# A change to a kernel

A Trainium2 kernel in raw Bass. Each change is traced through the code before it is run; then its result is given, and at the end why.

## The inputs

From the reference program:

~~~python
D_MODEL = 1024
BATCH = 1
SEQ = 256
DEPTH = 2
D_FF = 2816
GDN_HEADS = 8
GDN_DK = 128
GDN_DV = 128
CONV_K = 4
CHUNK = 64
MLA_HEADS = 8
Q_LORA = 384
KV_LORA = 256
QK_NOPE = 128
QK_ROPE = 64
V_HEAD = 128
ROPE_THETA = 10000.0
Q_BLOCK = 128
EPS = 1e-6
N_MOD = 9
GDN_QK = GDN_HEADS * GDN_DK
GDN_V = GDN_HEADS * GDN_DV
GDN_CONV_C = 2 * GDN_QK + GDN_V
MLA_QK = QK_NOPE + QK_ROPE
IN_SIZES = (GDN_CONV_C, GDN_V, GDN_HEADS, GDN_HEADS, Q_LORA, KV_LORA, QK_ROPE, D_MODEL, D_MODEL)
N_IN = GDN_CONV_C + GDN_V + 2 * GDN_HEADS + Q_LORA + KV_LORA + QK_ROPE + 2 * D_MODEL
MEM_LEN = 256
RMS_EPS = 1e-6
NEG_INF = -1e30
FOX_HEAD_DIM = 64
FOX_HEADS = (D_MODEL // 2) // FOX_HEAD_DIM
DIFF_QK_DIM = 64
DIFF_V_DIM = 2 * DIFF_QK_DIM
DIFF_HEADS = (D_MODEL // 2) // DIFF_V_DIM
ATTN_IN_WIDTH = 3 * FOX_HEADS * FOX_HEAD_DIM + FOX_HEADS + DIFF_HEADS * (4 * DIFF_QK_DIM + DIFF_V_DIM)
MLSTM_HEADS = 4
MLSTM_V_DIM = D_MODEL // MLSTM_HEADS
MLSTM_QK_DIM = MLSTM_V_DIM // 2
def setup_inputs(seed=0):
    out = dict(first_inputs(seed))
    for name, value in second_inputs(seed + 1).items():
        if name != "x":
            out[name + "_2"] = value
    return out
def setup_inputs(seed=0):
    import zlib
    import numpy as np
    out = dict(_drawn_inputs(seed))
    spreads = {}
    factors = {'mla_q_lat_gain': 7.07,
     'mla_kv_lat_gain': 3.098,
     'mla_q_norm': 7.186,
     'mla_k_norm': 7.267,
     'mix_norm_2': 4.035,
     'xattn_norm_2': 8.0,
     'mem_norm_2': 8.0,
     'ffn_norm_2': 4.45,
     'diff_lq2_2': 4.779,
     'diff_lk2_2': 8.0,
     'diff_subln_2': 7.915,
     'mlstm_b_i_2': 8.0,
     'mlstm_head_norm_2': 8.0,
     'ffn_conv_b_2': 4.237,
     'final_norm_2': 2.812}
    for name, (base, spread) in spreads.items():
        noise = np.random.default_rng([zlib.crc32(name.encode()), seed]).standard_normal(out[name].shape)
        drawn = base * np.exp(spread * noise) if base else spread * noise
        out[name] = __import__('jax').numpy.asarray(drawn.astype(out[name].dtype))
    for name, factor in factors.items():
        out[name] = (out[name] * factor).astype(out[name].dtype)
    return out
~~~

## The kernel

This version passes the check below. Parts that the changes do not touch are left out, as marked.

~~~python
from contextlib import ExitStack
import math
import numpy as np
import concourse.bass as bass
from concourse import mybir
F32 = mybir.dt.float32
I32 = mybir.dt.int32
ALU = mybir.AluOpType
ACT = mybir.ActivationFunctionType
AXX = mybir.AxisListType.X
P = 128
T = 256
# ... lines 13 to 16 left out
NF = DFF // P
# ... lines 18 to 29 left out
MIX_FILL = dict(keys=28, queries=16, decay0=41, ti0=4, level01=10, level02=10, level03=2, level04=2, level05=2,
# ... lines 31 to 36 left out
FILL_START = dict(fox=6, mlstm=4)
# ... lines 38 to 67 left out
_C1 = dict(ada_b=72, norm_ffn1=8, norm_mix=8, norm_ffn2=8, conv=96, a_neg=1, dt=1, out_gain=1,
           q_lat_gain=3, kv_lat_gain=2, qn_nope=1, qn_rope=1, kn_nope=1, kn_rope=1)
_C2 = dict(mix=8, xattn=8, mem=8, ffn=8, cw=3 * 44, cb=44)
_CS = dict(c=8, fox_bf=1, subln=1, mconv=32, b_i=1, b_f=1, head=8, final=8,
           lq1=64, lk1=64, lq2=64, lk2=64)
_CK = dict(ones=128, ident=128, cmask=512, bmask=512, upper=128, levels=7 * 128, rot=128, half=256,
# ... lines 74 to 96 left out
EVENTS = ("slab_used", "bank_free", "products_for_dve", "products_for_act", "operands_of_dve", "operands_of_act",
# ... lines 98 to 106 left out
def build(nc, wstream, astream, crow, xT, memT, pos, par1, par2, pars, const, outT):
    ctx = ExitStack()
    with ctx:
# ... lines 110 to 128 left out
        std = sb("std", [P, T])
# ... lines 130 to 134 left out
        arena = sb("arena", [P, 26200])
        psum = ctx.enter_context(nc.psum_tensor("psum", [P, 8, 512], F32))
# ... lines 137 to 139 left out
        ones, ident, upper, rot = K("ones"), K("ident"), K("upper"), K("rot")
# ... lines 141 to 149 left out
        def S(name, j=0):
            a = CS[name][0] + j
            return psm[:, a:a + 1]
        def area(at, *shape):
            n = int(np.prod(shape))
            v = arena[:, at:at + n]
            if len(shape) == 1:
                return v
            names = "abcd"[:len(shape)]
            kw = {m: s for m, s in zip(names, shape)}
            return v.rearrange(f"p ({' '.join(names)}) -> p {' '.join(names)}", **kw)
# ... lines 161 to 175 left out
        TMP = 14336
# ... lines 177 to 190 left out
        eg = area(TMP + 11264, 4, P)
        raw = area(8192, RAWS, 2, T + 3)
        rows4 = [area(TMP + 7168, 4, 2 * T), sq[:].rearrange("p (j a) t -> p j (a t)", a=2)]
        sql = area(TMP + 6144, 5, T)
        stdq, msq, stdk, msk = (area(TMP + 7424 + T * n, T) for n in range(4))
        sp, beta = area(TMP + 8448, T), area(TMP + 8448 + T, T)
        go = area(TMP + 9216, 8, T)
        kn, qn, qr = area(2048, 8, T), area(4096, 8, T), area(0, 4, T)
        qg = area(1024, 4, T)
        ksq = area(TMP + 6144, 8, T)
        vm = area(6144, 2, 1024)
        krs = area(TMP, 8, T)
        ms8 = area(TMP, 8, T)
        rs8 = area(TMP + 2048, 8, T)
        sq4 = area(TMP + 4096, 4, T)
        kr = area(TMP + 5120, T)
        LB = area(TMP + 6144, 2, 2, 2, T)
# ... lines 208 to 214 stand in the diff
        memx = area(TMP + 9216, KD, T)
        h2 = aring[:, 0:2].rearrange("p a (b t) -> p (a b) t", t=T)
        og = area(4096, 8, T)
        xv = area(8192, 2, 1024)
        memg = area(12288, KD, T)
        sqm = area(TMP, KD, T)
        stdm, msm = area(TMP + 2048, T), area(TMP + 2048 + T, T)
        xq, xk = area(4096, 8, T), area(TMP + 4096, 8, T)
        xvm = area(2048, 2, 1024)
        GC, BC, NEG_EG = 0, 16, 32
        MX, NM, SM, RC = 64, 72, 80, 88
        FC, EM = 96, 112
        LAM = 128
        RT = 132
        SUBLN = 134
        FIRST = 136
        RQ, MQ, GAINS = 144, 160, 176
        BLOCKS = (slice(0, 64), slice(64, P))
        def blocks_of(b, rows):
            return psum[rows, b].rearrange("p (u t) -> p u t", t=64)
# ... lines 235 to 237 left out
        bank_free = sem("bank_free")
        products_for_dve = sem("products_for_dve")
# ... lines 240 to 244 left out
        sems = dict(operands_of_act=operands_of_act, functions_for_dve=functions_for_dve, operands_of_dve=operands_of_dve, inputs_for_act=inputs_for_act)
# ... lines 246 to 274 left out
        decays_ready = sem("decays_ready")
        decays_out = sem("decays_out")
        rows_free = sem("rows_free")
        rows_in = sem("rows_in")
        inputs_in = sem("inputs_in")
        mem_in = sem("mem_in")
        y_out = sem("y_out")
        fills_ready = sem("fills_ready")
        arena_free = sem("arena_free")
        result_ready = sem("result_ready")
        def col(at, b, n=1):
            return small[:, at + b:at + b + n]
        def heads_plan(kind):
            u = []
            if kind == "mla":
                for i in range(MH):
                    u.append(dict(maps=[([qn[:, i], qg[:, i // 2]], [kn[:, i], krs[:, i]])],
                                  v=[[vm[:, t, i * P:(i + 1) * P]] for t in range(2)], out=[qn[:, i]],
# ... lines 293 to 305 stand in the diff
                for i in range(LH):
                    u.append(dict(maps=[([qa[:, i]], [qa[:, 4 + i]])],
                                  v=[[xv[:, t, i * 256 + j * P:i * 256 + (j + 1) * P] for j in range(2)]
                                     for t in range(2)], out=[h[:, 2 * i], h[:, 2 * i + 1]],
                                  causal=True, kind=kind, start=True, stop=True))
            if kind == "mem":
                for i in range(XH):
                    u.append(dict(maps=[([xq[:, 2 * i], xq[:, 2 * i + 1]], [xk[:, 2 * i], xk[:, 2 * i + 1]])],
                                  v=[[xvm[:, t, i * 256 + j * P:i * 256 + (j + 1) * P] for j in range(2)]
                                     for t in range(2)], out=[h[:, 2 * i], h[:, 2 * i + 1]],
                                  causal=False, kind=kind, start=True, stop=True))
            return u
        def width(kind, t):
            return T if kind == "mem" or t else P
        def score_bank(kind, i):
            return i if kind == "mem" else i % 2 * 2
        def value_bank(kind, j):
            if kind == "fox":
                return 6 + j // 2 % 2
            if kind == "diff":
                return 6 if j < DH - 1 else 7
            return 6 + j % 2
        def memory_bank(kind, job):
            return 7 if kind == "diff" or job == 0 else 1 + 2 * (job % 2)
        first_down = [layer * SLABS_1 + n for layer in range(DEPTH) for n in (22, SLABS_1 - 11)]
        first_down += [DEPTH * SLABS_1 + (layer + 1) * (SLABS_2 // 2) - 11 for layer in range(DEPTH)]
        quarter_sums = dict(M1=(0, 0), M2=(0, 2), M6=(0, 1), M5=(2, 0), M7=(2, 1), M3=(1, 0), M4=(3, 0))
        up_banks = dict(M1=(0, 0), M2=(0, 2), M6=(0, 1), M5=(1, 1), M7=(1, 2), M3=(1, 0), M4=(0, 3))
        quick_up = [SLABS_1 - 33, SLABS_1, 2 * SLABS_1 - 33]
        block = ctx.enter_context(nc.Block())
        @block.sync
        def _(sp):
            sp.dma_start(x[:], xT).then_inc(x_in, 16)
            sp.dma_start(condb[:], crow.broadcast_to((P, D))).then_inc(cond_in, 16)
            sp.dma_start(ones, const[:, 0:P]).then_inc(norm_inputs_in, 16)
            for k in range(EARLY):
                for b in (k, KD + k):
                    sp.dma_start(ada_head[b], astream[b]).then_inc(head_landed[b], 16)
                if k == 0:
                    sp.dma_start(p1[:], par1.rearrange("l p n -> p l n")).then_inc(gains_in, 16)
                if k < RING:
                    sp.dma_start(ring[:, k], wstream[k]).then_inc(landed[k], 16)
                else:
                    sp.dma_start(early_slabs[:, k - RING], wstream[k]).then_inc(early_landed[k - RING], 16)
            b = HEAD + AHEAD
            for i in range(EARLY, SLABS):
                if i == EARLY + 1:
                    for dst, src in ((kst[:, P:], const[:, P:]), (posi, pos.broadcast_to((P, T))), (psm[:], pars),
                                     (p2[:], par2.rearrange("l p n -> p l n"))):
                        sp.dma_start(dst, src).then_inc(inputs_in, 16)
# ... lines 356 to 409 left out
        def _(pe):
# ... lines 411 to 476 left out
            def block_products(slot, new, bank, rhs, sums_ready):
                for name, (bk, c) in up_banks.items():
                    if name == "M6":
                        sums_ready()
                    for m in range(4):
                        x1, x2, t = rhs(2 * m), rhs(2 * m + 1), up_tokens[:, m]
                        w, v = dict(M1=(tile_at(slot, m), x1[:, 0:P]),
# ... lines 484 to 557 left out
            def quick_pairs(rhs, event):
# ... lines 559 to 561 left out
                for s in range(1, NF):
# ... lines 563 to 580 left out
                    else:
                        for name, (bk, c) in up_banks.items():
# ... lines 583 to 587 left out
                            for m in range(4):
                                x1, x2, t = rhs(2 * m), rhs(2 * m + 1), up_tokens[:, m]
                                w, v = dict(M1=(tile_at(slot, m), x1[:, 0:P]),
# ... lines 591 to 614 left out
            def down():
                first = at[0]
                rounds = first_down.index(first)
                units = [(p, m) for p in range(KD // 2) for m in range(NF // 2)]
                for j in range(11):
# ... lines 620 to 628 left out
                    mine = units[4 * j:4 * j + 4]
                    for p in sorted({p for p, m in mine}):
# ... lines 631 to 633 left out
                        for name, (bk, c) in quarter_sums.items():
                            need = dict(M6=2, M5=2, M7=2, M3=3).get(name, 0)
# ... lines 636 to 638 left out
                            for u, (q, m) in enumerate(mine):
# ... lines 640 to 643 left out
                                w, v = dict(M1=(tile_at(slot, u), x1[:, 0:P]),
# ... lines 645 to 652 left out
                                if m == NF // 2 - 1 and name in ("M6", "M7", "M3", "M4"):
                                    mm.then_inc(products_for_dve, 1)
# ... lines 655 to 668 left out
            def token_roots():
                pe.wait_ge(operands_of_dve, cnt.next("operands_of_dve"))
                for t in range(2):
                    mm = pe.transpose(psum[:, 5, t * P:(t + 1) * P], std[:, t * P:(t + 1) * P], ident)
                mm.then_inc(products_for_dve, 1)
            def memory_filler():
# ... lines 675 to 677 left out
                def fill(kind, tiles):
# ... lines 679 to 694 left out
                    if kind == "fox" and done[0] == FILL_START["fox"] + sum(FILL_FOX):
                        pe.wait_ge(memory_moved, base + done[0] // TPS)
                return fill
            def sum_heads(n512, src, first=0):
                for b in range(n512):
                    mm = pe.matmul(psum[:, first + b], lhsT=ones, rhs=src[:, 2 * b:2 * b + 2].rearrange("p a t -> p (a t)"),
                                   start=True, stop=True)
                mm.then_inc(products_for_act, 1)
            def halved():
# ... lines 704 to 717 left out
                def late():
                    assert done[0] == 2 * TPS
                    pe.wait_ge(operands_of_dve, cnt.next("operands_of_dve"))
                    for f in range(2 * TPS):
                        n, k = f // 4, 4 + f % 4
                        if f % TPS == 0:
                            slab_wait(at[0])
                        mm = pe.matmul(psum[:, n // 2, n % 2 * T:(n % 2 + 1) * T],
                                       lhsT=tile_at(at[0] % RING, f % TPS), rhs=h[:, k], start=False,
                                       stop=k == KD - 1, skip_group_check=True)
                        if f % TPS == 7:
                            mm.then_inc(products_for_dve, 1)
                        if f % TPS == TPS - 1:
                            mm.then_inc(slab_used, 1)
                            at[0] += 1
                    cnt.seen["bank_free"] += 4
                return early, late
            def attention(kind, fill=None, tiles=(), ahead={}, behind={}):
                units = heads_plan(kind)
                n = len(units)
# ... lines 738 to 748 stand in the diff
                                                   lhsT=qs[a][:, t * P:(t + 1) * P], rhs=ks[a][:, 0:w],
                                                   start=a == 0, stop=a == len(qs) - 1)
                        mm.then_inc(products_for_dve, 1)
                    if fill:
                        fill(kind, tiles[i])
                    if 0 <= i - 1 < n:
                        u = units[i - 1]
                        pe.wait_ge(operands_of_dve, cnt.next("operands_of_dve", 2 if kind == "mem" and i == n else 1))
                        for t in range(2):
                            for k in range(2):
                                if u["causal"] and k > t:
                                    continue
                                m = (i - 1) // 2 if kind == "mem" else 0
                                mm = pe.transpose(psum[:, 4 + (i - 1) % 2, k * T + t * P:k * T + (t + 1) * P],
                                                  LB[:, (i - 1) % 2, m, t, k * P:(k + 1) * P], ident)
                        mm.then_inc(products_for_act, 1)
                    if 0 <= i - 2 < n:
                        u = units[i - 2]
                        j = i - 2
                        pe.wait_ge(operands_of_act, cnt.next("operands_of_act"))
                        if kind == "mem" and j == n - 1:
                            pe.wait_ge(operands_of_dve, cnt.next("operands_of_dve"))
                        for d in range(len(u["v"][0])):
                            bk = value_bank(kind, j)
                            out = psum[:, bk, d * T:(d + 1) * T]
                            pe.matmul(out, lhsT=u["v"][0][d], rhs=PT[:, j % 2, 0], start=u["start"],
                                      stop=False, skip_group_check=True)
                            c = P if u["causal"] else 0
                            mm = pe.matmul(out[:, c:T], lhsT=u["v"][1][d], rhs=PT[:, j % 2, 1, c:T],
                                           start=False, stop=u["stop"], skip_group_check=True)
                        if u["out"]:
                            mm.then_inc(products_for_dve, 1)
                    if i in behind:
                        behind[i]()
                if kind != "diff":
# ... lines 784 to 825 left out
            def decay_columns():
                pe.wait_ge(operands_of_dve, cnt.next("operands_of_dve"))
                for a in range(4):
                    mm = pe.transpose(psum[:, 5, a * P:(a + 1) * P], ba[:, a // 2, a % 2 * P:(a % 2 + 1) * P], ident)
                mm.then_inc(products_for_dve, 1)
# ... lines 831 to 833 left out
            def keys_by_keys(g):
# ... lines 835 to 839 left out
                mm.then_inc(products_for_dve, 1)
            def inverse(g, fill):
                def square_products(bank, lhs, rhs, blocks=(0, 1), signals=(products_for_act, products_for_dve), **flags):
                    for u in range(8):
                        for r in blocks:
                            rows = BLOCKS[r]
                            mm = pe.matmul(psum[rows, bank + r, 64 * u:64 * u + 64], lhsT=lhs(rows, u), rhs=rhs(rows, u),
# ... lines 847 to 849 left out
                def own(v):
                    return lambda rows, u: v[rows, u, rows]
                def unit(rows, u):
                    return ident[rows, rows]
                opens = dict(start=lambda u: u == 0, stop=lambda u: False)
                adds = dict(start=lambda u: False, stop=lambda u: False)
                alone = dict(start=lambda u: True, stop=lambda u: True)
# ... lines 857 to 863 left out
                mm.then_inc(products_for_dve, 1)
                for u in range(8):
                    for r, rows in enumerate(BLOCKS):
                        pe.matmul(psum[rows, 4 + r, 64 * u:64 * u + 64], lhsT=unit(rows, u), rhs=TTI[rows, u, rows],
                                  start=u == 0, stop=False, skip_group_check=True)
                fill(f"ti{g}")
                for s in range(1, 6):
# ... lines 871 to 877 left out
                    square_products(4, own(XB), own(TTI), signals=(products_for_act, products_for_act if s < 5 else products_for_dve), **adds)
# ... lines 879 to 885 left out
            def last_block():
# ... lines 887 to 892 left out
                mm.then_inc(products_for_dve, 1)
            def delta_rule(layer, fill):
                fill("keys")
# ... lines 896 to 900 left out
                for g in range(2):
# ... lines 902 to 905 left out
                    for u in range(8):
                        j, c = u // 2, u % 2
                        pe.transpose(psum[:, u // 4, u % 4 * P:(u % 4 + 1) * P],
                                     qkv[:, 16 + 4 * g + j, c * P:(c + 1) * P], ident)
                    for j in range(4):
                        mm = pe.transpose(psum[:, 2, j * P:(j + 1) * P], qkv[:, 8 + 4 * g + j, 0:P], ident)
# ... lines 912 to 918 left out
                    mm.then_inc(products_for_dve, 1)
# ... lines 920 to 924 left out
                    mm.then_inc(products_for_dve, 1)
# ... lines 926 to 930 left out
                    mm.then_inc(products_for_dve, 1)
# ... lines 932 to 936 left out
                    mm.then_inc(products_for_dve, 1)
# ... lines 938 to 945 left out
                    mm.then_inc(products_for_dve, 1)
            def mla(layer, fill):
# ... lines 948 to 956 left out
                pe.matmul(psum[:, 4, 0:T], lhsT=rot, rhs=kr, start=True, stop=True).then_inc(products_for_dve, 1)
# ... lines 958 to 978 left out
                mm.then_inc(products_for_dve, 1)
# ... lines 980 to 991 left out
            def cross(layer):
                linear(8, KD, lambda k: h2[:, k], event="operands_of_dve", after={1: norm})
                attention("mem")
# ... lines 995 to 1024 left out
            for t in range(2):
                mm = pe.transpose(psum[:, 5, t * P:(t + 1) * P], fr[:, 0, t * P:(t + 1) * P], ident)
            mm.then_inc(products_for_dve, 1)
            fresh()
            fill = memory_filler()
            fill("fox", FILL_START["fox"])
            pe.wait_ge(operands_of_dve, cnt.next("operands_of_dve"))
            attention("fox", fill, FILL_FOX)
# ... lines 1033 to 1045 left out
            for t in range(2):
                mm = pe.transpose(psum[:, 5, t * P:(t + 1) * P], fr[:, 1, t * P:(t + 1) * P], ident)
            mm.then_inc(products_for_dve, 1)
# ... lines 1049 to 1067 left out
        def _(act):
# ... lines 1069 to 1072 left out
            def norm(kt, shift=None, dst=None, squared=False, std=std[:]):
# ... lines 1074 to 1079 left out
                E(std, psum[:, 7, 0:T], ACT.Ln, bias=epsc[:, 0:1], scale=1.0 / (kt * P)).then_inc(functions_for_dve, 1)
                act.drain()
                E(std, std, ACT.Exp, scale=-0.5).then_inc(functions_for_dve, 1)
# ... lines 1083 to 1115 left out
            def memory_gain(layer):
                a = C2["mem"][0]
# ... lines 1118 to 1163 left out
            def mixer(layer):
# ... lines 1165 to 1222 left out
                move("keys")
# ... lines 1224 to 1226 left out
                for g in range(2):
# ... lines 1228 to 1234 left out
                    def take(dst, bank, rows):
                        act.wait_ge(products_for_act, cnt.next("products_for_act"))
                        E(dst, blocks_of(bank, rows), ACT.Identity).then_inc(operands_of_act, 1)
# ... lines 1238 to 1262 left out
                act.wait_ge(inputs_for_act, cnt.next("inputs_for_act"))
                E(sq[:], qn, ACT.Square).then_inc(functions_for_dve, 1)
                move("rotation")
                log_and_exp()
                act.wait_ge(products_for_act, cnt.next("products_for_act"))
                E(small[:, RQ:RQ + 16], psum[:, 3, 0:16], ACT.Ln, bias=epsc[:, 0:1], scale=1.0 / 192
                  ).then_inc(functions_for_dve, 1)
                act.drain()
                E(small[:, RQ:RQ + 16], small[:, RQ:RQ + 16], ACT.Exp, scale=-0.5).then_inc(functions_for_dve, 1)
                move("query_root")
                attention("mla")
                cnt.seen["slab_used"] = base + 77
            def attention(kind, evacuate=None, tiles=()):
                units = heads_plan(kind)
                n = len(units)
                for i in range(n + 2):
                    if i < n:
                        b = i % 2
                        act.wait_ge(inputs_for_act, cnt.next("inputs_for_act"))
                        for m in range(len(units[i]["maps"])):
                            for t in range(2):
                                dst = src = LB[:, b, m, t, 0:width(kind, t)]
                                last = E(dst, src, ACT.Exp, bias=col(NM, b * 4 + m * 2 + t),
                                         **({} if kind == "mlstm" else
                                            dict(accum_out=col(SM, b * 4 + m * 2 + t))))
                        if kind == "mlstm":
                            last = E(col(EM, b * 2, 2), col(EM, b * 2, 2), ACT.Exp)
                        last.then_inc(functions_for_dve, 1)
                    if evacuate:
                        evacuate(kind, tiles[i])
                    if 0 <= i - 1 < n:
                        act.wait_ge(products_for_act, cnt.next("products_for_act"))
                        bp = (i - 1) % 2
                        E(PT[:, bp, 0], psum[:, 4 + bp, 0:T], ACT.Identity)
                        E(PT[:, bp, 1, P:T], psum[:, 4 + bp, T + P:2 * T], ACT.Identity).then_inc(operands_of_act, 1)
            def memory_attention():
                def weights(i):
                    act.wait_ge(inputs_for_act, cnt.next("inputs_for_act"))
                    for t in range(2):
                        c = 4 * (i % 2) + 2 * (i // 2) + t
                        last = E(LB[:, i % 2, i // 2, t], psum[:, i, t * T:(t + 1) * T], ACT.Exp, bias=col(NM, c),
                                 scale=XSCALE, accum_out=col(SM, c))
                    last.then_inc(functions_for_dve, 1)
# ... lines 1306 to 1351 left out
            norm(KD, std=stdm)
# ... lines 1353 to 1358 left out
            evacuate("fox", FILL_START["fox"])
            attention("fox", evacuate, FILL_FOX)
# ... lines 1361 to 1377 left out
        def _(dve):
# ... lines 1379 to 1385 left out
            def inverse_root(r=None, m=None, rr=None, events=1):
                r = std[:] if r is None else r
# ... lines 1388 to 1398 left out
            def root_of_mean(n, r=std[:], m=ms[:]):
# ... lines 1400 to 1403 left out
            def norm(src, kt, gain, dst, shifted=True):
                root_of_mean(kt * P)
                for k in range(kt):
                    STT(out=dst[:, k], in0=src[:, k], scalar=gain(k), in1=std[:], op0=ALU.mult,
                           op1=ALU.mult).then_inc(sems["inputs_for_act" if shifted else "operands_of_dve"], 1)
            def both(v, n=2):
                return v.unsqueeze(1).broadcast_to((v.shape[0], n, T))
# ... lines 1411 to 1417 left out
            def scale_memory():
                root_of_mean(KD * P, stdm, msm)
                TT(memx, memx, both(stdm, KD), ALU.mult).then_inc(inputs_for_act, 1)
            def token_roots():
                dve.wait_ge(products_for_dve, cnt.next("products_for_dve"))
# ... lines 1423 to 1434 left out
            def halves():
                for j in range(4):
                    if j % 2 == 0:
                        dve.wait_ge(products_for_dve, cnt.next("products_for_dve"))
# ... lines 1439 to 1473 left out
            def token_sums(src, dst, m, n):
                v = src[:, 2 * m:2 * m + 2 * n].rearrange("p (m j) (l t) -> p m j l t", j=2, l=2)
# ... lines 1476 to 1557 left out
            def down(gcol, turn=None, scaled_to=None, gain=None):
                def product():
                    dve.wait_ge(products_for_dve, cnt.next("products_for_dve"))
# ... lines 1561 to 1603 left out
            def early_inputs():
# ... lines 1605 to 1613 left out
                for k in range(KD):
# ... lines 1615 to 1620 left out
                    TT(h[:, k], x[:, k], std[:], ALU.mult)
# ... lines 1622 to 1626 left out
            def first_pair(dst):
                dve.wait_ge(slab_used, cnt.next("slab_used"))
                V.tensor_copy(small[:, FIRST:FIRST + 2], psum[:, 4:6, T])
                TT(dst[0], psum[:, 4, 0:T], std[:], ALU.mult)
                return TT(dst[1], psum[:, 5, 0:T], std[:], ALU.mult)
            def first_mixed():
                dve.wait_ge(slab_used, cnt.next("slab_used"))
                V.tensor_copy(col(FIRST, 0, 3)[:, 0:3:2], psum[:, 4:6, T])
                for a in range(2):
                    TT(ba[:, a], psum[:, 4, 0:T], std[:], ALU.mult)
                D()
                V.tensor_copy(col(FIRST, 1)[0:32], psum[32:64, 4, T:T + 1])
                TT(ba[0:32, 1], psum[32:64, 4, 0:T], std[32:64], ALU.mult)
                TT(lat[:, 0], psum[:, 5, 0:T], std[:], ALU.mult)
                for half in (slice(0, 64), slice(64, P)):
                    V.tensor_copy(col(FIRST, 3)[half], psum[64:P, 4, T:T + 1])
                    TT(lat[half, 5], psum[64:P, 4, 0:T], std[64:P], ALU.mult)
# ... lines 1644 to 1672 left out
            def unscaled(v, n):
                shift_column(v, n)
                return dict(scaled_to=v[:, :, 0:T], gain=lambda k: mulc[:, 8 * n + k:8 * n + k + 1])
# ... lines 1676 to 1693 left out
            def conv_taps(dst, src, taps):
                nt = len(taps)
                first = 4 - nt
                for a in range(2):
                    TS(dst[a], src[:, a, first:first + T], taps[0](a), None, ALU.mult)
                for j in range(1, nt):
                    D()
                    for a in range(2):
                        last = STT(out=dst[a], in0=src[:, a, first + j:first + j + T], scalar=taps[j](a),
                                   in1=dst[a], op0=ALU.mult, op1=ALU.add)
                return last
            def conv_layer(n, tap, dst, turn=None, root=None):
                for n0, _, b in jobs(2 * n, KD):
                    if root is None:
                        V.tensor_copy(cbuf[:, :, 3:3 + T], b).then_inc(bank_free, 1)
                    else:
                        TT(cbuf[:, :, 3:3 + T], b, both(root), ALU.mult).then_inc(bank_free, 1)
                    D()
                    conv_taps([dst[:, n0], dst[:, n0 + 1]], cbuf,
                                               [lambda a, j=j: tap(j, n0 + a) for j in range(4)]).then_inc(inputs_for_act, 1)
                    D()
                    if turn is not None:
                        ada_sums(turn + n0 // 2)
            def attention(kind, scale, evacuate=None, tiles=()):
                units = heads_plan(kind)
                n = len(units)
                def stage(i):
                    b = i % 2
                    nm = len(units[i]["maps"])
                    dve.wait_ge(products_for_dve, cnt.next("products_for_dve"))
                    for m in range(nm):
                        s = psum[:, score_bank(kind, i) + m].rearrange("p (a t) -> p a t", a=2)
                        dst = LB[:, b, m]
                        mask = (K("bmask") if kind == "diff" else K("cmask")).rearrange("p (a t) -> p a t", a=2)
                        for t in range(2):
                            w = width(kind, t)
                            d, k, z = dst[:, t, 0:w], mask[:, t, 0:w], s[:, t, 0:w]
                            if kind == "mlstm":
                                TT(d, k, sq[:, i, 0:w], ALU.add)
                            elif kind == "mla":
                                STT(out=d, in0=z, scalar=col(RQ, 8 * t + i), in1=k, op0=ALU.mult, op1=ALU.add)
                            else:
                                STT(out=d, in0=z, scalar=scale, in1=k, op0=ALU.mult, op1=ALU.add)
                        D()
                        if kind == "fox":
                            for t in range(2):
                                w = width(kind, t)
                                TT(dst[:, t, 0:w], dst[:, t, 0:w], sq[:, i, 0:w], ALU.subtract)
                            D()
                        for t in range(2):
                            V.tensor_reduce(col(MX, b * 4 + 2 * m + t, 1), dst[:, t, 0:width(kind, t)], AXX, ALU.max)
                    D()
                    w = 2 * nm
                    mx, nmx = col(MX, b * 4, w), col(NM, b * 4, w)
                    if kind == "fox":
# ... lines 1749 to 1759 left out
                def normalise(i):
                    b = i % 2
                    nm = len(units[i]["maps"])
                    dve.wait_ge(functions_for_dve, cnt.next("functions_for_dve"))
                    sm, rc = col(SM, b * 4, 2 * nm), col(RC, b * 4, 2 * nm)
                    if kind == "mlstm":
                        for t in range(2):
                            w = width(kind, t)
                            STT(out=LB[:, b, 0, t, 0:w], in0=psum[:, b * 2, t * T:t * T + w], scalar=scale,
                                in1=LB[:, b, 0, t, 0:w], op0=ALU.mult, op1=ALU.mult, accum_out=col(SM, b * 4 + t))
                        D()
                        TS(rc, sm, -1.0, None, ALU.mult)
                        D()
                        TT(rc, rc, sm, ALU.max)
                        D()
                        TT(rc, rc, col(EM, b * 2, 2), ALU.max)
                        D()
                        V.reciprocal(rc, rc)
                    else:
                        V.reciprocal(rc, sm)
                    D()
                    if kind == "diff":
                        TS(col(RC, b * 4 + 2, 2), col(RC, b * 4 + 2, 2), col(LAM, 2), None, ALU.mult)
                        D()
                        for t in range(2):
                            v = LB[:, b, 1, t, 0:width(kind, t)]
                            TS(v, v, col(RC, b * 4 + 2 + t), None, ALU.mult)
                        D()
                    for t in range(2):
                        r = col(RC, b * 4 + t)
                        w = width(kind, t)
                        v = LB[:, b, 0, t, 0:w]
                        if kind == "diff":
                            last = STT(out=v, in0=v, scalar=r, in1=LB[:, b, 1, t, 0:w], op0=ALU.mult, op1=ALU.subtract)
                        else:
                            last = TS(v, v, r, None, ALU.mult)
                    last.then_inc(operands_of_dve, 1)
                for i in range(n + 2):
                    if i < n:
                        stage(i)
                    if 0 <= i - 1 < n:
                        normalise(i - 1)
                    if 0 <= i - 2 < n and units[i - 2]["out"]:
                        j = i - 2
                        dve.wait_ge(products_for_dve, cnt.next("products_for_dve"))
                        bk = value_bank(kind, j)
                        for d, dst in enumerate(units[j]["out"]):
                            last = V.tensor_copy(dst, psum[:, bk, d * T:(d + 1) * T])
                    if evacuate:
                        evacuate(tiles[i])
                if kind != "diff":
                    last.then_inc(operands_of_dve, 1)
            def memory_attention():
                def cols_of(at, i):
                    return col(at, 4 * (i % 2) + 2 * (i // 2), 2)
                def maximum(i):
                    dve.wait_ge(products_for_dve, cnt.value("products_for_dve", i + 1))
# ... lines 1817 to 1819 left out
                def normalise(i):
# ... lines 1821 to 1823 left out
                    for t in range(2):
                        v = LB[:, i % 2, i // 2, t]
                        last = TS(v, v, col(RC, 4 * (i % 2) + 2 * (i // 2) + t), None, ALU.mult)
                    last.then_inc(operands_of_dve, 1)
                def output(i):
                    dve.wait_ge(products_for_dve, cnt.value("products_for_dve", XH + i + 1))
# ... lines 1830 to 1842 left out
                cnt.seen["products_for_dve"] += 2 * XH
            def scaled(dst, src, scalar, r):
                return STT(out=dst, in0=src, scalar=scalar, in1=r, op0=ALU.mult, op1=ALU.mult)
# ... lines 1846 to 1875 left out
            def mixer_inputs(layer):
# ... lines 1877 to 1911 left out
                dve.wait_ge(products_for_dve, cnt.next("products_for_dve"))
# ... lines 1913 to 1926 left out
            def delta_rule(layer):
                U8 = upper.unsqueeze(1).broadcast_to((P, 8, P))
                I8 = ident.unsqueeze(1).broadcast_to((P, 8, P))
# ... lines 1930 to 1935 left out
                def product():
                    dve.wait_ge(products_for_dve, cnt.next("products_for_dve"))
                convolve(layer, 8)
                for g in range(2):
# ... lines 1940 to 1964 left out
                    def take(dst, bank, rows):
                        product()
                        return V.tensor_copy(dst, blocks_of(bank, rows))
# ... lines 1968 to 2011 left out
            def mla(layer):
                base = layer * SLABS_1
                hv = [slice(0, 64), slice(64, 128)]
# ... lines 2015 to 2031 left out
                dve.wait_ge(products_for_dve, cnt.next("products_for_dve"))
                TT(kr, kr, cosT[:], ALU.mult)
                TT(std[:], psum[:, 4, 0:T], sinT[:], ALU.mult)
                D()
                TT(kr, kr, std[:], ALU.add)
# ... lines 2037 to 2065 left out
                dve.wait_ge(products_for_dve, cnt.next("products_for_dve"))
# ... lines 2067 to 2080 left out
            def cross(layer):
                root_of_mean(KD * P)
                for n0, n, b in jobs(8, KD):
                    TT(xq[:, n0:n0 + n], b, both(std[:]), ALU.mult).then_inc(bank_free, 1)
                memory_attention()
                residual(KD, None, scaled_to=h2, gain=lambda k: L2(layer, "ffn", k))
            def conv_ffn(layer):
# ... lines 2088 to 2101 left out
                for s in range(NF):
                    dve.wait_ge(slab_used, cnt.next("slab_used"))
                    if s in CONV_QUICK:
# ... lines 2105 to 2108 left out
                        TT(cbuf[:, :, 3:3 + T], quads[:, 8:12].rearrange("p (a u) t -> p a (u t)", a=2), both(std[:]),
                           ALU.mult)
                    else:
                        TT(cbuf[:, :, 3:3 + T], psum[:, s % 4].rearrange("p (a t) -> p a t", a=2), both(std[:]),
# ... lines 2113 to 2160 left out
            for layer in range(DEPTH):
# ... lines 2162 to 2184 left out
                for n0, n, b in jobs(8, KD):
                    v = gates[:, 8 + n0:8 + n0 + n]
                    TT(v, v, b, ALU.mult)
                    D()
                    TT(v, v, gates[:, n0:n0 + n], ALU.add).then_inc(bank_free, 1)
                    if n0 < 6:
                        ada_sums(base + SLABS_1 - 40 + n0 // 2)
                if layer == 1:
                    D().then_inc(arena_free, 1)
                    gains(layer, 1)
                    modulation(layer, 2)
                residual(KD, 32, turn=base + SLABS_1 - 37, **unscaled(bare, 2))
                norm(x, KD, lambda k: mulc[:, 16 + k:17 + k], h)
                quick_swiglu(base + SLABS_1 - 33, turn=base + SLABS_1 - 33)
                if layer == 0:
                    modulation(1, 0)
                    down(40, turn=base + SLABS_1 - 11, **unscaled(bare, 0))
                else:
# ... lines 2203 to 2209 stand in the diff
            D().then_inc(operands_of_dve, 1)
            for n0, n, b in jobs(17, KD):
# ... lines 2212 to 2222 stand in the diff
                    for g in range(4):
                        last = V.tensor_copy(parts[:, g], b[32 * g:32 * g + 32, 0])
                    last.then_inc(bank_free, 1)
                    D()
                    TT(parts[:, 0:2], parts[:, 0:2], parts[:, 2:4], ALU.add)
                    D()
                    TT(parts[:, 0], parts[:, 0], parts[:, 1], ALU.add)
                    D()
                    TT(fr[0:32, 0], parts[:, 0], std[0:32], ALU.mult)
                    D()
                    TS(fr[:, 0], fr[:, 0], S("fox_bf"), None, ALU.add)
                if n0 == 4:
                    square_memory()
                if n0 == 12:
                    scale_memory()
            D().then_inc(inputs_for_act, 1)
            token_roots()
            for n0, n, b in jobs(8, KD, first=1):
# ... lines 2241 to 2250 left out
                if n0 == 0:
# ... lines 2252 to 2254 left out
                    V.memset(std[:], 1.0)
# ... lines 2256 to 2259 left out
                if n0 == 2:
# ... lines 2261 to 2263 left out
                    V.tensor_tensor_scan(out=fr[:, 1], data0=std[:], data1=fr[:, 0], initial=0.0, op0=ALU.mult,
# ... lines 2265 to 2273 left out
            dve.wait_ge(products_for_dve, cnt.next("products_for_dve"))
# ... lines 2275 to 2278 left out
            attention("fox", 64.0 ** -0.5)
# ... lines 2280 to 2293 left out
            conv_layer(4, lambda j, n: S("mconv", 8 * j + n), qkv, root=std[:])
            for n0, n, b in ((n0 + 8, n, b) for n0, n, b in jobs(9, KD)):
                if n0 < 16:
                    TT(og[:, n0 - 8:n0 - 6], b, both(std[:]), ALU.mult).then_inc(bank_free, 1)
                else:
# ... lines 2299 to 2304 left out
                    TT(fr[0:32, 0], parts[0:32], std[0:32], ALU.mult)
                    TT(fr[0:32, 1], parts[32:64], std[32:64], ALU.mult)
# ... lines 2307 to 2313 left out
            for n0, n, b in jobs(8, KD, first=1):
# ... lines 2315 to 2317 left out
                if n0 == 2:
                    dve.wait_ge(functions_for_dve, cnt.next("functions_for_dve", 4 + 2))
                    STT(out=gate4[:, 0], in0=fr[:, 1], scalar=0.0, in1=ms[:], op0=ALU.min, op1=ALU.subtract)
                    V.memset(std[:], 1.0)
                    D()
                    V.tensor_tensor_scan(out=fr[:, 1], data0=std[:], data1=gate4[:, 0], initial=0.0, op0=ALU.mult,
# ... lines 2324 to 2327 left out
            dve.wait_ge(products_for_dve, cnt.next("products_for_dve"))
# ... lines 2329 to 2349 left out
            for a in range(2):
                v = h[:, 4 * a:4 * a + 4]
                TT(v, v, both(std[:], 4), ALU.mult).then_inc(result_ready, 1)
# ... lines 2353 to 2377 left out
def quarter_slabs(w):
    t = weight_tiles(w)
    n, k = t.shape[:2]
    units = t.reshape(n // 2, 2, k // 2, 2, P, P).transpose(0, 2, 1, 3, 4, 5).reshape(-1, 4, P, P)
    return slabs_of(units.reshape(-1, 4, 4, P, P).swapaxes(1, 2))
# ... lines 2383 to 2395 left out
def lay_out(i):
    w, ada = [], []
    par1, par2 = [], []
    for l in range(DEPTH):
        ada.append(np.asarray(i["ada_w"][l]).T.reshape(ADA, P, D))
# ... lines 2401 to 2405 left out
        w.append(first_up)
        w.append(quarter_slabs(i["ffn1_w2"][l]))
# ... lines 2408 to 2411 left out
        w.append(slabs_of(*[weight_tiles(t) for t in (narrow_groups(b, a, kp), ql, kl)], k, q))
        fills = slabs_of(v, *[weight_tiles(t) for t in (z, ga, gb)])
        qu = np.asarray(i["mla_w_q_up"][l]).reshape(384, MH, 192)
        w.append(fills[:13])
        ku = np.asarray(i["mla_w_kv_up"][l]).reshape(256, MH, 256)
        w.append(slabs_of(weight_tiles(ku[:, :, :P].reshape(256, -1))))
        w.append(fills[13:15])
        w.append(slabs_of(weight_tiles(qu[:, :, :P].reshape(384, -1)), weight_tiles(qu[:, :, P:].reshape(384, -1)),
                          tps=12))
        w.append(token_slabs(ku[:, :, P:].reshape(256, -1), per=1024))
        w.append(fills[15:])
        w.append(slabs_of(weight_tiles(i["w_branch_a"][l])))
        w.append(slabs_of(weight_tiles(i["w_branch_b"][l])))
        w.append(slabs_of(weight_tiles(i["w_out"][l])))
        w.append(quarter_pair_slabs(i["ffn2_w1"][l], i["ffn2_w3"][l]))
        w.append(quarter_slabs(i["ffn2_w2"][l]))
        qn, kn = np.asarray(i["mla_q_norm"][l]), np.asarray(i["mla_k_norm"][l])
        par1.append(np.concatenate([
# ... lines 2430 to 2434 left out
    for l in range(DEPTH):
        if l == 0:
# ... lines 2437 to 2439 left out
            w.append(slabs_of(*[weight_tiles(t) for t in (fq, dq, fk, dk, ff)]))
            w.append(token_slabs(np.concatenate([fv, dv], 1)))
            out = i["attn_w_out_2"][0]
        else:
# ... lines 2444 to 2446 left out
            w.append(slabs_of(*[weight_tiles(t) for t in (qk, og, narrow_groups(ig, fg))]))
            w.append(token_slabs(v))
            out = i["mlstm_w_out_2"][0]
        wkv = np.asarray(i["xattn_wkv_2"][l])
        w.append(slabs_of(weight_tiles(wkv[:, :D])))
        w.append(token_slabs(wkv[:, D:]))
        w.append(halved_slabs(out) if l == 0 else slabs_of(weight_tiles(out)))
        w.append(slabs_of(weight_tiles(i["xattn_wq_2"][l])))
        w.append(slabs_of(weight_tiles(i["xattn_wo_2"][l])))
        up = np.asarray(i["ffn_w_up_2"][l])
        w.append(quarter_pair_slabs(up[:, :DFF], up[:, DFF:]))
        w.append(quarter_slabs(i["ffn_w_down_2"][l]))
        par2.append(np.concatenate([cols(i["mix_norm_2"][l]), cols(i["xattn_norm_2"][l]), cols(i["mem_norm_2"][l]),
# ... lines 2460 to 2471 left out
    return dict(wstream=stream, astream=np.concatenate(ada), crow=np.asarray(i["c"]).reshape(1, D), xT=act_layout(i["x"]), memT=act_layout(i["mem_2"]),
                pos=np.asarray(i["positions"]).reshape(1, T).astype(np.int32), par1=np.stack(par1),
                par2=np.stack(par2), pars=pars, const=constants())
def constants():
# ... lines 2476 to 2481 left out
    for s in range(7):
        b = 2 << s
        new = (i[:, None] // b == i[None, :] // b) & (i[None, :] % b >= b // 2) & (i[:, None] % b < b // 2)
        levels.append(np.where(new, -1.0 if s else 1.0, 0.0))
# ... lines 2486 to 2509 left out
~~~

## The check

Each version is built for the chip and then run in the instruction-level simulator with its race detector on. The run must end, and the outputs must be finite and agree with the reference within bounds. A version can fail by a data race, a semaphore race, a deadlock, NaN or inf, wrong values, a read of memory that it has not written, or a refusal by the build. The simulator fills memory that was never written with NaN and refuses most reads of bytes that still belong to an earlier tile. The race detector takes semaphore waits and drains, with what follows from them, as order. Queue order serves between TensorE's matmuls and transposes, except in the row-tile case below; on another engine it does not order a compute instruction's write after an earlier compute instruction's read, whatever the distance. It also counts as data races, when nothing orders them, two engines on one PSUM bank and 32-partition quadrant, reads included; two matmuls from different row tiles of one tiling mode into one bank and quadrant; and two Pool instructions in which different Q7 cores both read or both write the same 16 partitions, the cores being counted from each operand's start partition. A wait on an engine's compute instruction covers its earlier compute instructions. Most reads of SBUF or PSUM bytes last written under another tensor's name are refused, padding included.

## Change 1, to the kernel above

~~~diff
--- before.py
+++ after.py
@@ -208,7 +208,7 @@
         PT = area(TMP + 8192, 2, 2, T)
         qa = area(0, 8, T)
         ka = area(2048, 8, T)
-        kz = area(4096, 16, T)
+        kf, kd = area(4096, 4, T), area(5120, 4, T)
         va = area(8192, 2, 8, P)
         vd = area(10240, 2, 4, P)
         fr = area(11264, 2, T)
@@ -293,13 +293,14 @@
                                   causal=True, kind=kind, start=True, stop=True))
             if kind == "fox":
                 for i in range(FH):
-                    u.append(dict(maps=[([qa[:, i // 2]], [kz[:, i]])],
+                    rows = slice(64 * (i % 2), 64 * (i % 2) + 64)
+                    u.append(dict(maps=[([qa[rows, i // 2]], [kf[rows, i // 2]])],
                                   v=[[va[:, t, i]] for t in range(2)], out=[h[:, i // 2]] if i % 2 else [],
                                   causal=True, kind=kind, start=i % 2 == 0, stop=i % 2 == 1))
             if kind == "diff":
                 for i in range(DH):
-                    u.append(dict(maps=[([qa[:, 4 + i]], [kz[:, 8 + 2 * i]]),
-                                        ([qa[:, 4 + i]], [kz[:, 9 + 2 * i]])],
+                    u.append(dict(maps=[([qa[0:64, 4 + i]], [kd[0:64, i]]),
+                                        ([qa[64:P, 4 + i]], [kd[64:P, i]])],
                                   v=[[vd[:, t, i]] for t in range(2)], out=[h[:, 4 + i]],
                                   causal=True, kind=kind, start=True, stop=True))
             if kind == "mlstm":
@@ -738,11 +739,20 @@
                 for i in range(n + 2):
                     if i in ahead:
                         ahead[i]()
-                    for s in range(n) if kind == "mem" and i == 0 else (i,) if kind != "mem" and i < n else ():
+                    if kind == "fox" and i < n and i % 2 == 0:
+                        for t in range(2):
+                            for s in (i, i + 1):
+                                qs, ks = units[s]["maps"][0]
+                                w = width(kind, t)
+                                mm = pe.matmul(psum[:, score_bank(kind, s), t * T:t * T + w],
+                                               lhsT=qs[0][:, t * P:(t + 1) * P], rhs=ks[0][:, 0:w], start=True, stop=True)
+                                if t == 1:
+                                    mm.then_inc(products_for_dve, 1)
+                    for s in range(n) if kind == "mem" and i == 0 else (i,) if kind not in ("mem", "fox") and i < n else ():
                         if kind == "mem":
                             pe.wait_ge(bank_free, cnt.value("bank_free", s + 1 - n))
-                        for m, (qs, ks) in enumerate(units[s]["maps"]):
-                            for t in range(2):
+                        for t in range(2):
+                            for m, (qs, ks) in enumerate(units[s]["maps"]):
                                 for a in range(len(qs)):
                                     w = width(kind, t)
                                     mm = pe.matmul(psum[:, score_bank(kind, s) + m, t * T:t * T + w],
@@ -2203,7 +2213,6 @@
                     gains(layer, 2)
                     down(40, scaled_to=h, gain=lambda k: L2(0, "mix", k))
                 ada_sums(base + SLABS_1)
-            V.memset(kz, 0.0)
             V.memset(va, 0.0)
             D()
             root_of_mean(KD * P)
@@ -2212,11 +2221,8 @@
                 if n0 < 8:
                     TT(qa[:, n0:n0 + n], b, both(std[:]), ALU.mult).then_inc(bank_free, 1)
                 elif n0 < 16:
-                    for a in range(2):
-                        k2 = 2 * (n0 - 8 + a)
-                        TT(kz[0:64, k2], b[0:64, a], std[0:64], ALU.mult)
-                        last = TT(kz[64:128, k2 + 1], b[64:128, a], std[64:128], ALU.mult)
-                    last.then_inc(bank_free, 1)
+                    keys = kf[:, n0 - 8:n0 - 6] if n0 < 12 else kd[:, n0 - 12:n0 - 10]
+                    TT(keys, b, both(std[:]), ALU.mult).then_inc(bank_free, 1)
                 else:
                     parts = sq[0:32, 0:4]
                     V.memset(fr[:, 0], 0.0)
~~~

### Trace

1. Hunks in order.
 - Views: `kz` (arena 4096 to 8191) becomes `kf` (4096 to 5119) and `kd` (5120 to 6143).
 - Plan: fox and diff maps become 64-row slices of `qa` and `kf`/`kd`.
 - PE attention: fox scores are issued two heads at a time on even `i`. The other kinds loop `t` outside `m`. Banks 0 to 3 and `products_for_dve` are touched.
 - The memset of `kz` goes.
 - DVE: key evacuation becomes one `TT` per job, with one `bank_free` increment as before.

2. Sizes and indices. Each of `kf` and `kd` is 4 x 256 = 1024 columns, so they end at 5120 and 6144, below `va` at 8192. Key jobs are n0 = 8, 10, 12, 14. They write `kf[:, 0:2]`, `kf[:, 2:4]`, `kd[:, 0:2]` and `kd[:, 2:4]`, which covers all eight blocks. Previously block B put rows 0:64 into `kz[2B]` and rows 64:128 into `kz[2B+1]`. Fox head 5 used `kz[:, 5]`, which is block 2 rows 64:128; now it is `kf[64:128, 2]`. Diff head 3 used `kz[14]` and `kz[15]`, block 7; now it is `kd[.., 3]`, block 7. The mapping agrees.

3. Does dropping the zeros change the product? Zero rows removed the other head's half of `qa`. A contraction over only 64 rows gives the same sum, with `qa[rows, i // 2]` taking the same rows as the keys. Every row and column read (0:w with w 128 or 256) is written by the `TT`. Columns 6144 to 8191 lose their writer; among printed lines only `kz` used them in this phase, and its printed readers are all replaced. No NaN enters here.

4. Does the removed memset carry an ordering? It was a DVE write without a wait or an increment. `V.memset(va, 0.0)` and the `D()` stay, so earlier DVE reads of the area are drained before the key writes. Those writes now happen later than the memset did, so reads by other engines that were ordered before the memset are ordered before them too. No semaphore count was attached.

5. Operand legality. `TT(keys, b, both(std[:]), ...)` has the form of the `qa` line: a two-block PSUM input, an SBUF input, an SBUF output, all 128 partitions. The old form wrote halves; the new one has one PSUM tensor input, as allowed. The matmuls have K=64 and M=128, with lhsT and rhs both starting at partition 0 or both at 64. The Trainium skill's tensor engine page ("TensorE: Matmul & The Clock Gate") takes the row tile from the operands' start partition, with 0/32/64/96 as starts. The output starts at partition 0. N is 128 or 256, inside one bank.

6. Fox, PE queue. At i=0: head 0 t=0 into bank 0, head 1 t=0 into bank 2, head 0 t=1 with increment, head 1 t=1 with increment. i=1: transposes of head 0. i=2: heads 2 and 3 into banks 0 and 2. i=3: value of head 1 with increment. i=4: heads 4 and 5. i=5: value of head 3. i=6: heads 6 and 7. i=7: value of head 5. i=9: value of head 7.
 Relative increments are s0 s1 s2 s3 v1 s4 s5 v3 s6 s7 v5 v7. DVE waits: stage 0, 1, 2, 3, output 1, stage 4, 5, output 3, stage 6, 7, output 5, output 7. The sequences match, 12 on each side.

7. Two row tiles increment one semaphore: can stage 0's wait be met by head 1's increment? The same page says MATMULs start and end in program order, even across tiles, and that a single increment on the last is sound. So head 0's t=1 increments first. If stage 0 does run late, the count is simply higher, with bank 0 already complete.

8. Two row tiles in one bank and quadrant? Even heads always use rows 0:64 and bank 0; odd heads rows 64:128 and bank 2, by `i % 2 * 2`. Within the pair the concurrent matmuls never share a bank. Each `start=True` at t=1 clears only written bits in its own bank, leaving the finished t=0 columns intact, and nothing accumulates later.

9. Bank 2 is now written one iteration earlier. For i=2, head 3 overwrites head 1's scores. At i=1 the PE waited for `operands_of_dve` of normalise(0). DVE order in its iteration 1 is stage(1), then normalise(0), so that increment covers stage(1)'s reads of bank 2. For i=6, the i=5 wait is on normalise(4), issued after stage(5); head 7 may overwrite bank 2. Bank 0 is covered by the same wait. At i=0 the wait on `operands_of_dve` just before `attention("fox", ...)` precedes both banks; what separated the old head 1 write from it was only head 0's scores and `fill`. The DVE lines that raise it (2275 to 2278) are left out, but bank 0 rested on the same wait. Fill jobs land in bank 7 for job 0 and otherwise 1 or 3 by `memory_bank`, never in 0 or 2.

10. DVE reading bank 0 in stage(i) while PE writes bank 2 for head i+1: different banks. ACT reads banks 4 and 5. No collision. `LB` and `PT` writes keep their old places.

11. Diff. At i=0: m=0 rows 0:64 to bank 0, m=1 rows 64:128 to bank 1, for t=0 and then t=1. Odd i uses banks 2 and 3. Again one row tile per bank. The sole increment sits on m=1, t=1, and the tensor engine page's program-order completion makes it cover m=0 of the other row tile. Reuse at i=2 follows the i=1 wait on normalise(0), after stage(0).

12. Transition: bank 2 last held fox head 7 from row tile 64, and diff i=1 writes it from row tile 0. Queue order does not serve there. In fox's i=8 the PE waited for normalise(7), which comes after stage(7) read the bank, and that read followed head 7's increment. The write is therefore ordered through a semaphore. Banks 1 and 3 held full-array fills, with evacuation by ACT in lines left out; their place relative to the diff scores is unchanged.

13. Other kinds: mla, mlstm and mem each have one map, so swapping `t` and `m` leaves their order alone. `mem`, with two operands in that map, keeps `a` innermost and its start/stop pairs adjacent.

14. Weighing: no counted wait, index, bank or operand turned out faulty. The riskiest new access is head i+1's early write into bank 2, closed by `last.then_inc(operands_of_dve, 1)` in normalise(i-2), which follows stage(i-1). The second risk is the two row tiles on one semaphore, closed by in-order completion. Left-out lines might still use `kz`, which no printed line suggests. The forecast is a pass.

Verdict before the run: it passes the check (chance of passing: 86 in 100).

### Result

The version failed with a data race.

~~~text
RaceCondition: Single-core race (core 0)
WRITE(arena) without proper synchronization with prior op WRITE(arena) which is DVE instruction #2125, but this WRITE is only synchronized with DVE instructions through #2124.
Prior Instruction I-17272 : DVE TensorScalarPtr out=[dt.float32@arena_set+21504:[[26200, 128], [1, 128]]] in=[dt.float32@arena_set+21504:[[26200, 128], [1, 128]], dt.float32@small_set+92:[[256, 128], [1, 1]]] op0=AluOpType.mult reverse0=False op1=AluOpType.bypass reverse1=False apply_transpose=False is_tensor_scalar_addr=False is_scalar_tensor_tensor=False is_tensor_tensor_scan=False negate_second_output=False 
Current Instruction I-17275 : DVE TensorScalarPtr wait:S[products_for_dve]>=184 out=[dt.float32@arena_set+21504:[[26200, 128], [1, 128]]] in=[dt.float32@psum_set+1024:[[4096, 128], [1, 128]], 0.125, dt.float32@kst_set+256:[[2689, 128], [1, 128]]] op0=AluOpType.mult reverse0=False op1=AluOpType.add reverse1=False apply_transpose=False is_tensor_scalar_addr=False is_scalar_tensor_tensor=True is_tensor_tensor_scan=False negate_second_output=False 
~~~

## Trying a fix

Both instructions are DVE writes to `LB[:, 1, 0, 0]`: arena 21504 is 20480 + 1024. The prior one scales t=0 in `normalise` with RC column 92; the current one is the fox `stage` reading bank 2 (psum 1024), whose wait for 184 covers DVE only through #2124. With the pairing line, head i+1's scores increment at even i, before the PE waits for `normalise(i-1)` and transposes that slot. So `stage(3)` can overwrite what `normalise(1)` writes and the transposes read; heads 5 and 7 repeat it. Step 10 kept `LB` in its old place wrongly. The odd head's increment must follow these transposes. The value matmul of head i-2 does, and has no increment yet. Holding the pair itself back would deadlock, since `normalise(i-1)` follows `stage(i)`.

~~~diff
--- before.py
+++ after.py
@@ -747,5 +747,5 @@
                                 mm = pe.matmul(psum[:, score_bank(kind, s), t * T:t * T + w],
                                                lhsT=qs[0][:, t * P:(t + 1) * P], rhs=ks[0][:, 0:w], start=True, stop=True)
-                                if t == 1:
+                                if t == 1 and (s == i or i == 0):
                                     mm.then_inc(products_for_dve, 1)
                     for s in range(n) if kind == "mem" and i == 0 else (i,) if kind not in ("mem", "fox") and i < n else ():
@@ -787,5 +787,5 @@
                             mm = pe.matmul(out[:, c:T], lhsT=u["v"][1][d], rhs=PT[:, j % 2, 1, c:T],
                                            start=False, stop=u["stop"], skip_group_check=True)
-                        if u["out"]:
+                        if u["out"] or i < n:
                             mm.then_inc(products_for_dve, 1)
                     if i in behind:
~~~

Stages 3, 5 and 7 now wait on value matmuls 0, 2 and 4, which follow the paired scores, the wait on `normalise` and the transposes. The order stays s0 s1 s2 s3 v1 s4 s5 v3 s6 s7 v5 v7, twelve increments. Each moved one still precedes the old score position, and the value's ACT input needs no later stage, so no deadlock appears. Every other kind already has an output. A fault hidden behind the first is the remaining risk. Chance of passing: 88 in 100.

The patched version passed the check.

The run confirms that the three moved increments order stages 3, 5 and 7 behind the scaling and the transposes, and that no second fault hid behind the first; the patched version was not run on a chip. It is a cure. One sentence of the try needs correcting: the wait for 184 does not by itself cover DVE through #2124. For `stage(3)`, the PE had waited only for `normalise(0)` when it issued that increment, so the order through #2124 can come only from the `D()` in front of the scaling in `normalise(1)`. The row-tile pairs stay, but each of these stages again waits for a value matmul and the ACT copy that feeds it, so an earlier start of `stage` is given up.

## Why change 1 failed

The rule is that queue order on DVE does not order a second write behind a first one, nor behind another engine's reads; it comes from the check and the message. Before the change, head 3's scores were issued at i=3, behind the i=2 wait on `operands_of_dve` and head 1's transposes, so the wait on `products_for_dve` in `stage(3)` implied both.

A chip would be harmed by the code's order (not run): `stage(3)` may overwrite `LB[:, 1, 0]` while the PE still has to transpose head 1 from it, after `fill`.

The trace in hindsight. Step 10 went wrong: "`LB` and `PT` writes keep their old places." The writes do keep their places in DVE's queue, but the wait of `stage(3)` lost its meaning, because the increment that meets it moved ahead of a PE wait. Step 9 saw the early issue and tested it only for PSUM banks; step 6 matched counts without asking what each increment implies.

The printed lines show it: in the PE loop the score block precedes `pe.wait_ge(operands_of_dve, ...)` and the transposes of `LB[:, (i - 1) % 2, ...]`, while `stage` writes `LB[:, b, m]` after only `dve.wait_ge(products_for_dve, ...)`.

Step 14 consequently said that no counted wait was faulty, which is false for `stage(3)`, `stage(5)` and `stage(7)`; it named bank 2 and the shared semaphore as the risks and did not name `LB`. The count sequence of step 6 and the bank 2 result of step 9 hold, and the patched version keeps both.

To carry over. When a producer's instruction is issued earlier, past one of its own waits, list every buffer the consumer overwrites after that producer's increment, and check that the reuse of each did not rest on the skipped wait or on reads that now come later.
